# A change to a kernel

A Trainium2 kernel in raw Bass. Each change is traced through the code before it is run; then its result is given, and at the end why.

## The inputs

From the reference program:

~~~python
D_MODEL = 1024
BATCH = 1
SEQ = 512
DEPTH = 1
PLE_DIM = 256
EPS = 1e-6
GLA_HEADS = 4
GLA_DK = D_MODEL // 2 // GLA_HEADS
GLA_DV = D_MODEL // GLA_HEADS
GLA_RANK = 16
GLA_TAU = 16.0
GLA_CHUNK = 64
GLA_QK_W = GLA_HEADS * GLA_DK
GLA_V_W = GLA_HEADS * GLA_DV
ATT_GROUPS = ((128, 1), (512, 4), (2048, 16))
ATT_HEADS_PER_GROUP = 4
ATT_HEAD_DIM = 128
N_ATT_GROUPS = len(ATT_GROUPS)
N_ATT_HEADS = N_ATT_GROUPS * ATT_HEADS_PER_GROUP
ATT_W = ATT_HEADS_PER_GROUP * ATT_HEAD_DIM
ATT_BLOCK = 128
REL_BUCKETS = 32
REL_MAX_DIST = 2048
D_FF = 4 * D_MODEL
NEG_INF = -1e30
SPLIT_SIZES = (GLA_QK_W, GLA_QK_W, GLA_V_W, GLA_V_W, GLA_RANK,
               N_ATT_GROUPS * 3 * ATT_W, 2 * D_MODEL)
IN_COLS = sum(SPLIT_SIZES)
DEPTH_2 = 2
CHUNK = 64
A_HEADS = 4
A_WIDTH = D_MODEL
A_HEAD_DIM = A_WIDTH // A_HEADS
CONV_WIDTH = 4
B_HEADS = 8
B_WIDTH = D_MODEL
B_HEAD_DIM = B_WIDTH // B_HEADS
SB_BLOCK = 128
POOL_WINDOWS = (2, 4, 8, 16)
C_GROUPS = len(POOL_WINDOWS)
def setup_inputs(seed=0):
    out = dict(first_inputs(seed))
    for name, value in second_inputs(seed + 1).items():
        if name != "x":
            out[name + "_2"] = value
    return out
def setup_inputs(seed=0):
    import zlib
    import numpy as np
    out = dict(_drawn_inputs(seed))
    spreads = {}
    factors = {'ln1': 2.82,
     'b_a': 2.754,
     'gla_gn': 5.937,
     'ln3': 200.0,
     'post_norm_g_2': 2.889,
     'bias_i_2': 64.0,
     'head_norm_g_2': 4.201,
     'ln2': 7.067,
     'p': 3.075,
     'w_pp': 3.098,
     'w_pg': 4.45}
    for name, (base, spread) in spreads.items():
        noise = np.random.default_rng([zlib.crc32(name.encode()), seed]).standard_normal(out[name].shape)
        drawn = base * np.exp(spread * noise) if base else spread * noise
        out[name] = __import__('jax').numpy.asarray(drawn.astype(out[name].dtype))
    for name, factor in factors.items():
        out[name] = (out[name] * factor).astype(out[name].dtype)
    return out
~~~

## The kernel

This version passes the check below. Parts that the changes do not touch are left out, as marked.

~~~python
from contextlib import ExitStack
import numpy as np
import concourse.bass as bass
from concourse import mybir
F32 = mybir.dt.float32
F32R = mybir.dt.float32r
U32 = mybir.dt.uint32
ACT = mybir.ActivationFunctionType
ALU = mybir.AluOpType
AX = mybir.AxisListType.X
P = 128
SEQ = 512
MT = SEQ // P
D = 1024
KD = D // P
NCOL = 512
RING = 8
EPS = 1e-6
NEG = -1e30
GLA_HEADS, GLA_DK, GLA_DV, GLA_RANK, GLA_TAU, CHUNK = 4, 128, 256, 16, 16.0, 64
NCH = SEQ // CHUNK
ATT_HEADS, HD = 4, 128
ATT_GROUPS = ((128, 1), (512, 4), (2048, 16))
REL_BUCKETS, REL_MAX_DIST = 32, 2048
D_FF, PLE = 4 * D, 256
LSTM_HEADS, LSTM_HD, CONV = 4, 256, 4
SB_HEADS = 8
POOL_WINDOWS = (2, 4, 8, 16)
POOL_PAD = 16
# ... lines 30 to 32 left out
KEYS = (2 * P, P, P)
def bucket_one_hot():
    out = np.zeros((REL_BUCKETS + 1, sum(DIAG)), np.float32)
    half = REL_BUCKETS // 2
# ... lines 37 to 59 left out
    def slab(name, w, col, row=0, rows=D, banks=MT):
        slabs.append(Slab(name, [w[row + k * P:row + (k + 1) * P, col:col + NCOL] for k in range(rows // P)], banks))
# ... lines 62 to 113 left out
    for half in range(2):
# ... lines 115 to 132 left out
    for half in range(2):
        for i in range(2):
            slab(f"odd_out{half}", W["w_out_c_2"], i * NCOL, row=half * D)
    first = bank0 = used0 = 0
    filled = [0] * 4
    for at, s in enumerate(slabs):
        s.at, s.first, s.bank0, s.used0, s.end = at, first, bank0, used0, bank0 + s.banks
# ... lines 140 to 148 left out
def two_blocks(nc, W, out):
    slabs = plan_slabs(W)
    by_name = {}
# ... lines 152 to 156 left out
    with ctx:
        def sb(name, shape, dt=F32):
            return ctx.enter_context(nc.sbuf_tensor(name, shape, dt))
        def sem(name):
            return ctx.enter_context(nc.semaphore(name))
# ... lines 162 to 173 left out
        ident = sb("ident", [P, P])
# ... lines 175 to 177 left out
        before_neg = sb("before_neg", [P, P])
        sel = sb("sel", [LSTM_HEADS, LSTM_HEADS, P])
# ... lines 180 to 186 stand in the diff
        att_coef = sb("att_coef", [P, 48])
        decay = sb("decay", [P, 32])
# ... lines 189 to 192 left out
        lstm_b = sb("lstm_b", [LSTM_HEADS, 2])
        edges = sb("edges", [P, len(POOL_WINDOWS), POOL_PAD])
        proj = ctx.enter_context(nc.psum_tensor("proj", [P, 4, 512], F32))
        work = ctx.enter_context(nc.psum_tensor("work", [P, 4, 512], F32))
        def view(at, *shape):
            n = int(np.prod(shape))
            assert at + n <= ARENA, (at, shape)
            v = arena[:, at:at + n]
            names = "abc"[:len(shape)]
            if len(shape) == 1:
                return v
            return v.rearrange(f"p ({' '.join(names)}) -> p {' '.join(names)}", **{c: k for c, k in zip(names, shape)})
        aux1_hi = nc.alloc_sbuf_tensor_at("aux1_hi", [P, 4, SEQ], F32R, offset=arena_at + 4 * AUX1_AT)
        aux1_lo = nc.alloc_sbuf_tensor_at("aux1_lo", [P, 4, SEQ], F32R, offset=arena_at + 4 * (AUX1_AT + 4 * SEQ))
# ... lines 207 to 214 stand in the diff
        gla_v = view(12288, MT, D)
        gate_l1, gate_min = view(12288, 4, SEQ), view(14336, 4, SEQ)
        gla_state = view(16384, 2, GLA_HEADS, GLA_DV)
        reset, w_a2, gla_a = view(18432, SEQ), view(18944, SEQ), view(19456, SEQ)
        gla_att = view(18432, 4, SEQ)
        bias = [view(20480, 4, KEYS[0]), view(21504, 4, KEYS[1]), view(22016, 4, KEYS[2])]
# ... lines 221 to 229 left out
        ple_pp, ple_in, ple_sig = view(0, MT, D), view(4096, MT, PLE), view(5120, 2, SEQ)
        ln_f_row = view(8192, D)
# ... lines 232 to 239 left out
        lstm_h, gate_tmp = view(4096, MT, D), view(17408, 2, SEQ)
        sb_q, sb_k = [view(8192, 4, SEQ), view(4096, 4, SEQ)], [view(10240, 4, SEQ), view(6144, 4, SEQ)]
# ... lines 242 to 248 stand in the diff
        pool_raw, pool_sum, pooled = view(8192, 2, PADDED), view(9248, 2, PADDED), view(10304, 2, SEQ)
        diag_dram = [nc.dram_tensor(f"bias_diag{g}", (4, P * DIAG[g]), F32, kind="Internal") for g in range(3)]
        LN1, LN2, LN3, PRE, GN, HN, BA, PS, CONV_AT = 0, 8, 16, 24, 40, 48, 56, 60, 76
        params_loaded, x_loaded = sem("params_loaded"), sem("x_loaded")
# ... lines 253 to 256 left out
        proj_full, proj_free = sem("proj_full"), sem("proj_free")
        act_hi_ready, act_ready = sem("act_hi_ready"), sem("act_ready")
        aux_hi_ready, aux_ready = sem("aux_hi_ready"), sem("aux_ready")
        turned = sem("turned")
        vec_step, act_step, pool_step = sem("vec_step"), sem("act_step"), sem("pool_step")
        cols_full, cols_ready = sem("cols_full"), sem("cols_ready")
# ... lines 263 to 269 stand in the diff
        ktok_full, ktok_ready = sem("ktok_full"), sem("ktok_ready")
        gla_att_full, gla_att_ready = sem("gla_att_full"), sem("gla_att_ready")
        gla_upd_full, gla_state_ready = sem("gla_upd_full"), sem("gla_state_ready")
        gla_o_full, gla_o_copied, gla_gated = sem("gla_o_full"), sem("gla_o_copied"), sem("gla_gated")
# ... lines 274 to 276 left out
        p_scaled, pt_full, pv_done, att_o_copied = sem("p_scaled"), sem("pt_full"), sem("pv_done"), sem("att_o_copied")
# ... lines 278 to 280 left out
        ple_loaded, ple_done = sem("ple_loaded"), sem("ple_done")
# ... lines 282 to 287 left out
        lstm_kt_ready, lstm_upd_full, lstm_c_ready = sem("lstm_kt_ready"), sem("lstm_upd_full"), sem("lstm_c_ready")
        lstm_gated, ya_ready = sem("lstm_gated"), sem("ya_ready")
        sb_z_full, sb_abs, sb_l1, sb_t, sb_a = sem("sb_z_full"), sem("sb_abs"), sem("sb_l1"), sem("sb_t"), sem("sb_a")
        sb_at_full, sb_at_ready, sb_o_full, sb_o_copied = sem("sb_at_full"), sem("sb_at_ready"), sem("sb_o_full"), sem("sb_o_copied")
        yb_ready, post_loaded = sem("yb_ready"), sem("post_loaded")
# ... lines 293 to 300 left out
        ACT_AT = counted([("ln1", 8), ("gla", 8), ("mix", 8), ("ln2", 8), ("ln3", 8), ("pre0", 8), ("yb", 8),
                          ("pre1", 8), ("mixa", 8)])
        AUX_AT = counted([("att", 4), ("mlp", 4 * (D_FF // NCOL)), ("p", 2), ("ya", 8), ("pool", 16), ("mixb", 8)])
        TURN_AT = counted([("ln1", 8), ("gla", 8), ("ln2", 8), ("p", 2), ("ln3", 8), ("pre0", 8), ("ya", 8), ("yb", 8),
                           ("pre1", 8)])
# ... lines 306 to 311 stand in the diff
            hi, lo = (aux0_hi, aux0_lo) if tile < 4 else (aux1_hi, aux1_lo)
# ... lines 313 to 334 left out
        @block.sync
# ... lines 336 to 341 stand in the diff
                sp.dma_start(w_raw[:, b % RING, :] if len(src.shape) == 2 else
                             w_raw[:, b % RING, :].rearrange("p (k c) -> p k c", c=P), src)\
                  .then_inc(raw_loaded[b % RING], 16)
# ... lines 345 to 377 left out
            def step(ins):
                steps[0] += 1
                ins.then_inc(pool_step, 1)
                pool.wait_ge(pool_step, steps[0])
# ... lines 382 to 408 left out
        def _(act):
            steps = [0]
            def step(ins):
                steps[0] += 1
                ins.then_inc(act_step, 1)
                act.wait_ge(act_step, steps[0])
# ... lines 415 to 420 left out
            def prepare(end_):
                while prepared[0] < end_:
                    w_hi_of(prepared[0])
                    prepared[0] += 1
            def ahead(s):
                until = s
# ... lines 427 to 433 stand in the diff
            def fill_hi(pair, base, n, turn=None, gain=None, src=None, ready=None, after=0):
                if after:
                    act.wait_ge(proj_full, after)
                sem_, tile = (act_hi_ready, tile_of(pair)) if pair == "act" else (aux_hi_ready, tile_of(pair))
                for k in range(n):
                    hi, _ = tile(k)
                    if turn is not None:
                        act.wait_ge(turned, turn + k + 1)
                        if gain is None:
                            act.copy(hi, work[:, k % 4, :]).then_inc(sem_, 1)
                        else:
                            act.activation(hi, work[:, k % 4, :], ACT.Copy, scale=cols[:, gain + k:gain + k + 1])\
                               .then_inc(sem_, 1)
# ... lines 447 to 480 stand in the diff
            fill_hi("act", ACT_AT["ln1"], KD, turn=TURN_AT["ln1"], gain=LN1)
            ahead(a_slab)
# ... lines 483 to 514 left out
            for m in range(MT):
                for b in range(2):
# ... lines 517 to 524 stand in the diff
                for m in range(MT):
                    if n >= 2:
                        act.wait_ge(gla_gated, n - 1)
                    act.activation(gla_silu[:, n % 2, :], bank(s, m), ACT.Silu).then_inc(proj_free, 1)
# ... lines 529 to 566 left out
            for i, s in enumerate(by_name["mix_gate"]):
                ahead(s)
                for c in range(4):
                    act.activation(mix[:, 4 * i + c, :], bank(s, c), ACT.Sigmoid).then_inc(proj_free, 1)
            fill_hi("aux0", AUX_AT["att"], 4, src=att_o, ready=(att_o_copied, lambda k: k + 1))
            fill_hi("act", ACT_AT["gla"], KD, turn=TURN_AT["gla"], gain=GN, after=end("mix_gate"))
# ... lines 573 to 584 stand in the diff
                    act.wait_ge(proj_full, full + (c + 1))
                    if n0 + c >= 2:
                        act.wait_ge(squared, n + (c - 1))
                        act.wait_ge(aux_hi_ready, AUX_AT["mlp"] + n + (c - 1))
# ... lines 589 to 597 left out
            with act.Fori(0, LOOP_TURNS) as i:
# ... lines 599 to 616 left out
                for t in range(2):
                    up = LOOP_SLABS[3 * t]
                    loop_hi(KD)
                    loop_hi(4)
# ... lines 621 to 635 stand in the diff
                ahead(s)
                for m in range(MT):
                    if n >= 2:
# ... lines 639 to 648 stand in the diff
            act.wait_ge(lstm_f_ready, 1)
            step(act.activation(row["l1"], row["f"], ACT.Abs))
            step(act.activation(row["l1"], row["l1"], ACT.Exp, scale=-1.0))
            act.activation(row["l1"], row["l1"], ACT.Ln, bias=1.0).then_inc(lstm_l1, 1)
# ... lines 653 to 676 left out
            for s in by_name["lstm_o"]:
                ahead(s)
                for m in range(MT):
                    if n >= 2:
                        act.wait_ge(lstm_gated, n - 1)
# ... lines 682 to 689 stand in the diff
                for m in range(MT):
                    if n >= 2:
                        act.wait_ge(ya_ready, n - 1)
                    act.activation(gate_tmp[:, n % 2, :], bank(s, m), ACT.Silu).then_inc(proj_free, 1)
# ... lines 694 to 746 left out
            act.wait_ge(yb_ready, 2 * MT)
            for r in range(2):
# ... lines 749 to 760 stand in the diff
                for c in range(4):
                    act.activation(odd_z[:, 4 * i + c, :], bank(s, c), ACT.Silu).then_inc(proj_free, 1)
# ... lines 763 to 780 left out
            fill_hi("act", ACT_AT["mixa"], KD, src=odd_z, after=end("pool_in"),
                    ready=(proj_free, lambda k: by_name["pool_mix"][k // 4].bank0 + k % 4 + 1))
            for s in by_name["odd_out0"]:
# ... lines 784 to 793 stand in the diff
            def step(ins):
                steps[0] += 1
                ins.then_inc(vec_step, 1)
                vec.wait_ge(vec_step, steps[0])
            def bank(s, c):
                vec.wait_ge(proj_full, s.bank0 + c + 1)
                return proj[:, s.phys(c), :]
            def fill_lo(pair, base, n, turn=False, gain=None, src=None):
                hi_sem, sem_ = (act_hi_ready, act_ready) if pair == "act" else (aux_hi_ready, aux_ready)
                for k in range(n):
                    hi, lo = tile_of(pair)(k)
                    vec.wait_ge(hi_sem, base + k + 1)
                    v = work[:, k % 4, :] if turn else src[:, k, :]
                    if gain is None:
                        vec.tensor_tensor(lo, v, hi.bitcast(F32), ALU.subtract).then_inc(sem_, 1)
# ... lines 809 to 821 stand in the diff
                    vec.tensor_tensor(xm, xm, bank(s, m), ALU.add).then_inc(proj_free, 1)
            vec.wait_ge(params_loaded, 16 * 15)
# ... lines 824 to 839 left out
            vec.tensor_copy(gla_a[0:GLA_RANK, :], bank(by_name["gla_a"][0], 0)[0:GLA_RANK, :]).then_inc(proj_free, 1)
# ... lines 841 to 871 left out
            for n in range(NCH - 1):
                for h in range(GLA_HEADS):
# ... lines 874 to 879 left out
                    else:
# ... lines 881 to 887 stand in the diff
                    vec.wait_ge(proj_free, s.bank0 + m + 1)
# ... lines 889 to 1003 left out
            with vec.Fori(0, LOOP_TURNS) as turn:
                for t in range(2):
                    up, d0, d1 = LOOP_SLABS[3 * t:3 * t + 3]
# ... lines 1007 to 1015 stand in the diff
            for i, s in enumerate(by_name["ple_gate"]):
                for m in range(MT):
                    vec.wait_ge(proj_free, s.bank0 + m + 1)
                    g_ = ple_sig[:, n % 2, :]
# ... lines 1020 to 1032 stand in the diff
            vec.tensor_scalar(row["f"], bank(by_name["lstm_f"][0], 0)[0:H, :], lstm_b[:, 1:2], None, ALU.add)\
# ... lines 1034 to 1125 left out
            for i, s in enumerate(by_name["lstm_o"]):
                for m in range(MT):
                    vec.wait_ge(proj_free, s.bank0 + m + 1)
# ... lines 1129 to 1135 stand in the diff
                    vec.wait_ge(proj_free, s.bank0 + m + 1)
# ... lines 1137 to 1198 left out
            def layer_out(name, first, second):
                if name == "post0":
                    fill_lo("act", ACT_AT["yb"], KD, turn=True)
                else:
                    for i, s in enumerate(by_name[first]):
                        for m in range(MT):
# ... lines 1205 to 1222 stand in the diff
            step(vec.memset(pool_sum[:, :, 0:POOL_PAD], 0.0))
            n = 0
            def pool_lo_of(n):
                vec.wait_ge(aux_hi_ready, AUX_AT["pool"] + n + 1)
# ... lines 1227 to 1260 left out
        def _(pe):
# ... lines 1262 to 1269 left out
            def slab_block(s, j, kind, pair, k, tokens, wait_bank):
# ... lines 1271 to 1273 left out
                for c in range(4):
# ... lines 1275 to 1278 left out
                    a, b = ((hi[:, t], lo[:, t]), (wh, wl)) if kind == "tokens" else ((wh[:, f], wl[:, f]), (hi, lo))
                    ins = three(proj[:, c, :], *a, *b, j == 0, j == s.n - 1)
# ... lines 1281 to 1288 stand in the diff
                    def wait_bank(c):
# ... lines 1290 to 1297 stand in the diff
                    pe.wait_ge(proj_free, s0.bank0)
                if ready:
                    pe.wait_ge(ready[0], ready[1] + KD)
                with pe.Fori(0, len(ss)) as i:
                    for j in range(s0.n):
# ... lines 1303 to 1309 stand in the diff
                        pe.wait_ge(proj_free, s.need[0])
# ... lines 1311 to 1332 stand in the diff
            pe.wait_ge(params_loaded, 16 * 15)
            pe.transpose(work[:, 0, 0:CONV_AT], rows1[0:CONV_AT, :], ident[0:CONV_AT, 0:CONV_AT])
            pe.transpose(work[:, 0, P:P + 64], rows2[0:64, :], ident[0:64, 0:64]).then_inc(cols_full, 1)
            pe.wait_ge(rel_ready, 1)
            for n in range(12):
# ... lines 1338 to 1340 left out
                pe.matmul(work[:, 1 + n % 3, 0:DIAG[g]], rel_wide[0:REL_BUCKETS + 1, 4 * g + h, :],
                          one_hot[0:REL_BUCKETS + 1, DIAG_AT[g]:DIAG_AT[g] + DIAG[g]], start=True, stop=True)\
# ... lines 1343 to 1350 stand in the diff
                  .then_inc(gate_full, 1)
            slab(by_name["gla_q"][0], "features")
# ... lines 1353 to 1462 left out
            pe.wait_ge(proj_free, end("att_v2"))
            probs_turned(0)
            for u in range(12):
                if u + 1 < 12:
# ... lines 1467 to 1485 stand in the diff
                for at, s in enumerate(LOOP_SLABS):
                    t = at // 3
                    for j in range(s.n):
                        pe.wait_ge(lo_ready, i * LOOP_BLOCKS + (s.first + j + 1))
                        if at % 3:
# ... lines 1491 to 1505 stand in the diff
            pe.wait_ge(lstm_exps, 4)
            pe.wait_ge(act_ready, ACT_AT["pre0"] + KD)
# ... lines 1508 to 1545 left out
            for m in range(MT):
# ... lines 1547 to 1551 left out
                for half in range(2):
                    n = 2 * m + half
                    rows = slice(half * CHUNK, (half + 1) * CHUNK)
                    for h in range(H):
# ... lines 1556 to 1563 left out
                        if n < NCH - 1:
                            for kk in range(2):
                                hk = 2 * h + kk
                                if 8 * n + hk >= 4:
                                    pe.wait_ge(lstm_c_ready, 8 * n + hk - 3)
                                pe.matmul(work[:, hk % 4, 0:LSTM_HD + 1], k_wa[rows, m, h * LSTM_HD + kk * P:h * LSTM_HD + (kk + 1) * P],
# ... lines 1570 to 1577 stand in the diff
            def scores(u):
                half, h, nk = u // 16, u % 16 // MT, (u % MT + 1) * P
                if u % 16 == 0:
                    pe.wait_ge(proj_free, by_name["sb_k"][half].end)
# ... lines 1582 to 1603 left out
            for i in range(SB_STEPS):
# ... lines 1605 to 1611 left out
                if 1 <= i <= SB_UNITS:
# ... lines 1613 to 1622 stand in the diff
                if g + 1 < len(POOL_WINDOWS):
# ... lines 1624 to 1652 left out
~~~

## The check

Each version is built for the chip and then run in the instruction-level simulator with its race detector on. The run must end, and the outputs must be finite and agree with the reference within bounds. A version can fail by a data race, a semaphore race, a deadlock, NaN or inf, wrong values, a read of memory that it has not written, or a refusal by the build. The simulator fills memory that was never written with NaN and refuses most reads of bytes that still belong to an earlier tile.

## Change 1, to the kernel above

~~~diff
--- before.py
+++ after.py
@@ -180,7 +180,9 @@
         cols = sb("cols", [P, 140])
         eps_col, one_col = sb("eps_col", [P, 1]), sb("one_col", [P, 1])
         stat = sb("stat", [P, 16])
+        root = sb("root", [P, 16])
         rstd = sb("rstd", [P, 16])
+        scale = sb("scale", [P, MT])
         att_negmax = sb("att_negmax", [P, 48])
         att_sum = sb("att_sum", [P, 48])
         att_tmp = sb("att_tmp", [P, 48])
@@ -207,8 +209,8 @@
         rows1, rows2 = view(0, P), view(P, P)
         rel_rows, rel_wide = view(2 * P, 12), view(512, 12, P)
         one_hot, diag_stage = view(2048, sum(DIAG)), view(4096, 4 * sum(DIAG))
-        xs = view(12288, MT, D)
-        squares = view(12288, MT * D)
+        squares = view(12288, 16, NCOL)
+        root_diag = view(12288, MT, P)
         gla_o = view(0, MT, D)
         q_dec, k_in, k_out = view(4096, 4, SEQ), view(6144, 4, SEQ), view(8192, 4, SEQ)
         gla_b, k_tok = view(10240, 4, SEQ), view(10240, 4, SEQ)
@@ -242,7 +244,7 @@
         sb_v, sb_o = [view(12288, MT, SEQ), view(14336, MT, SEQ)], view(0, MT, D)
         sb_l, sb_at = view(16384, 2, SEQ), view(17408, 2, SEQ)
         sb_gate = view(12288, MT, SEQ)
-        y = view(8192, MT, D)
+        y, y_gain = view(8192, MT, D), view(0, MT, D)
         post_row = [view(16384, D), view(17408, D)]
         odd_z = view(0, 16, SEQ)
         PADDED = POOL_PAD + SEQ
@@ -263,7 +265,9 @@
         rel_ready, diag_full, diag_copied = sem("rel_ready"), sem("diag_full"), sem("diag_copied")
         diag_spilled = [sem(f"diag_spilled{g}") for g in range(3)]
         bias_loaded = sem("bias_loaded")
+        sums_ready, sums_added = sem("sums_ready"), sem("sums_added")
         root_ready, scaled = sem("root_ready"), sem("scaled")
+        x_gain_ready, scale_ready, y_added = sem("x_gain_ready"), sem("scale_ready"), sem("y_added")
         x_final = sem("x_final")
         gate_full, gate_l1_ready, gate_done = sem("gate_full"), sem("gate_l1_ready"), sem("gate_done")
         gla_exp, gla_rest = sem("gla_exp"), sem("gla_rest")
@@ -306,6 +310,7 @@
         NORM = {name: n for n, name in enumerate(("ln1", "ln2", "ln3", "pre0", "pre1"))}
         ROOT_AT = {name: n + 1 for n, name in enumerate(
             ("ln1", "gla", "ln2", "ln3", "ln_f", "pre0", "lstm", "post0", "pre1", "post1"))}
+        SUMS_AT = {name: n + 1 for n, name in enumerate(("ln1", "ln2", "ln3", "ln_f", "post0", "pre1", "post1"))}
         def end(name, which=-1):
             return by_name[name][which].end
         def aux(tile):
@@ -336,6 +341,23 @@
         def _(sp):
             for m in range(MT):
                 sp.dma_start(x[:, m, :], W["x"][0, m * P:(m + 1) * P, :]).then_inc(x_loaded, 16)
+            loads = [(rows1[LN1:LN1 + 8, :], W["ln1"].rearrange("a (k p) -> (a k) p", p=P)),
+                     (rows1[LN2:LN2 + 8, :], W["ln2"].rearrange("a (k p) -> (a k) p", p=P)),
+                     (rows1[LN3:LN3 + 8, :], W["ln3"].rearrange("a (k p) -> (a k) p", p=P)),
+                     (rows1[PRE:PRE + 16, :], W["pre_norm_g_2"].rearrange("a (k p) -> (a k) p", p=P)),
+                     (rows1[GN:GN + 8, :], W["gla_gn"].rearrange("a (k p) -> (a k) p", p=P)),
+                     (rows1[HN:HN + 8, :], W["head_norm_g_2"].rearrange("a (k p) -> (a k) p", p=P)),
+                     (rows1[BA:BA + 4, :], W["b_a"].rearrange("a (k p) -> (a k) p", p=P)),
+                     (rows1[PS:PS + 16, :], W["pool_scale_2"].rearrange("a (k p) -> (a k) p", p=P)),
+                     (rows2[0:64, :], W["conv_qk_2"].rearrange("t (k p) -> (t k) p", p=P)),
+                     (rel_rows[0:REL_BUCKETS, :], W["rel_bias"]),
+                     (one_hot[0:REL_BUCKETS + 1, :], W["bucket_one_hot"]),
+                     (w_a2[0:GLA_RANK, :], W["w_a2"]),
+                     (lstm_b[:, 0:1], W["bias_i_2"].rearrange("a h -> h a")),
+                     (lstm_b[:, 1:2], W["bias_f_2"].rearrange("a h -> h a")),
+                     (edges[:], bass.AP(W["pool_edges"].tensor, 0, [[0, P], [POOL_PAD, 4], [1, POOL_PAD]]))]
+            for dst, src in loads:
+                sp.dma_start(dst, src).then_inc(params_loaded, 16)
             def load(b, src):
                 if b >= RING:
                     sp.wait_ge(lo_ready, b - RING + 1)
@@ -427,7 +449,7 @@
                 while until.at + 1 < len(slabs) and (until is s or until.n == 0):
                     until = slabs[until.at + 1]
                 prepare(s.first + s.n)
-                prepare(until.first + max(until.n - 2, 0))
+                prepare(min(until.first + until.n, s.first + s.n + RING - 2))
             def bank(s, c):
                 act.wait_ge(proj_full, s.bank0 + c + 1)
                 return proj[:, s.phys(c), :]
@@ -447,34 +469,37 @@
                     else:
                         act.wait_ge(ready[0], ready[1](k))
                         act.copy(hi, src[:, k, :]).then_inc(sem_, 1)
-            def roots(name, src, n_rows, width):
-                for r in range(n_rows):
-                    s_ = src(r)
-                    ins = act.activation(squares[:, r * width:(r + 1) * width], s_, ACT.Square, accum_out=stat[:, r:r + 1])
-                    if r == n_rows - 1:
-                        step(ins)
-                act.activation(stat[:, 0:n_rows], stat[:, 0:n_rows], ACT.Sqrt, bias=eps_col[:, 0:1],
-                               scale=1.0 / width).then_inc(root_ready, 1)
-            loads = [(rows1[LN1:LN1 + 8, :], W["ln1"].rearrange("a (k p) -> (a k) p", p=P)),
-                     (rows1[LN2:LN2 + 8, :], W["ln2"].rearrange("a (k p) -> (a k) p", p=P)),
-                     (rows1[LN3:LN3 + 8, :], W["ln3"].rearrange("a (k p) -> (a k) p", p=P)),
-                     (rows1[PRE:PRE + 16, :], W["pre_norm_g_2"].rearrange("a (k p) -> (a k) p", p=P)),
-                     (rows1[GN:GN + 8, :], W["gla_gn"].rearrange("a (k p) -> (a k) p", p=P)),
-                     (rows1[HN:HN + 8, :], W["head_norm_g_2"].rearrange("a (k p) -> (a k) p", p=P)),
-                     (rows1[BA:BA + 4, :], W["b_a"].rearrange("a (k p) -> (a k) p", p=P)),
-                     (rows1[PS:PS + 16, :], W["pool_scale_2"].rearrange("a (k p) -> (a k) p", p=P)),
-                     (rows2[0:64, :], W["conv_qk_2"].rearrange("t (k p) -> (t k) p", p=P)),
-                     (rel_rows[0:REL_BUCKETS, :], W["rel_bias"]),
-                     (one_hot[0:REL_BUCKETS + 1, :], W["bucket_one_hot"]),
-                     (w_a2[0:GLA_RANK, :], W["w_a2"]),
-                     (lstm_b[:, 0:1], W["bias_i_2"].rearrange("a h -> h a")),
-                     (lstm_b[:, 1:2], W["bias_f_2"].rearrange("a h -> h a")),
-                     (edges[:], bass.AP(W["pool_edges"].tensor, 0, [[0, P], [POOL_PAD, 4], [1, POOL_PAD]]))]
-            for dst, src in loads:
-                act.dma_start(dst, src).then_inc(params_loaded, 16)
+            def head_roots(src):
+                act.preload_act_table_set("sqrt_and_others")
+                width = D // 4
+                for r in range(16):
+                    sq_ = squares[:, r // 2, (r % 2) * width:(r % 2 + 1) * width]
+                    ins = act.activation(sq_, src(r), ACT.Square, accum_out=stat[:, r:r + 1])
+                step(ins)
+                act.activation(root[:], stat[:], ACT.Sqrt, bias=eps_col[:, 0:1], scale=1.0 / width).then_inc(root_ready, 1)
+            def sum_squares(src, m, half, what=0):
+                col = (what * 2 + half) * MT + m
+                return act.activation(squares[:, col, :], src[:, m, half * NCOL:(half + 1) * NCOL], ACT.Square,
+                                      accum_out=stat[:, col:col + 1])
+            def halves_squared(src, half, ready):
+                for m in range(MT):
+                    act.wait_ge(ready[0], ready[1] + m + 1)
+                    ins = sum_squares(src, m, half)
+                return ins
+            def token_roots(name):
+                act.wait_ge(sums_added, SUMS_AT[name])
+                act.activation(root[:, 0:MT], stat[:, 0:MT], ACT.Sqrt, bias=eps_col[:, 0:1], scale=1.0 / D)\
+                   .then_inc(root_ready, 1)
+            def sqrt_table():
+                act.preload_act_table_set("sqrt_and_others")
             act.wait_ge(consts_ready, 1)
             act.wait_ge(x_loaded, 16 * MT)
-            roots("ln1", lambda r: x[:, r, :], MT, D)
+            sqrt_table()
+            for half in range(2):
+                for m in range(MT):
+                    ins = sum_squares(x, m, half)
+            ins.then_inc(sums_ready, 1)
+            token_roots("ln1")
             a_slab = by_name["gla_a"][0]
             prepare(a_slab.first + a_slab.n)
             act.wait_ge(cols_ready, 1)
@@ -517,8 +542,7 @@
                     act.wait_ge(gla_o_full, 2 * m + b + 1)
                     act.copy(gla_o[:, m, b * 512:(b + 1) * 512], work[:, b, :]).then_inc(gla_o_copied, 1)
             act.wait_ge(gla_o_copied, 2 * MT)
-            roots("gla", lambda r: gla_o[:, r // GLA_HEADS, (r % GLA_HEADS) * GLA_DV:(r % GLA_HEADS + 1) * GLA_DV],
-                  MT * GLA_HEADS, GLA_DV)
+            head_roots(lambda r: gla_o[:, r // GLA_HEADS, (r % GLA_HEADS) * GLA_DV:(r % GLA_HEADS + 1) * GLA_DV])
             n = 0
             for s in by_name["gla_r"]:
                 ahead(s)
@@ -573,12 +597,15 @@
             for s in by_name["gla_out"] + by_name["att_out"]:
                 ahead(s)
             fill_hi("act", ACT_AT["mix"], KD, src=mix, ready=(mix_ready, lambda k: k + 1), after=end("gla_out"))
-            for s in by_name["mix_out"]:
-                ahead(s)
-            act.wait_ge(proj_free, end("mix_out"))
+            mixes = by_name["mix_out"]
+            ahead(mixes[0])
+            sqrt_table()
+            halves_squared(x, 0, (proj_free, mixes[0].bank0))
+            ahead(mixes[1])
+            halves_squared(x, 1, (proj_free, mixes[1].bank0)).then_inc(sums_ready, 1)
+            token_roots("ln2")
             act.dma_start(ple_in, W["p"][0, 0].rearrange("(m p) c -> p m c", p=P)).then_inc(ple_loaded, 16)
             act.dma_start(ln_f_row, bass.AP(W["ln_f"].tensor, 0, [[0, P], [1, D]])).then_inc(ple_loaded, 16)
-            roots("ln2", lambda r: x[:, r, :], MT, D)
             fill_hi("act", ACT_AT["ln2"], KD, turn=TURN_AT["ln2"], gain=LN2, after=end("mix_out"))
             def mlp_turned(full, n, par, n0):
                 for c in range(4):
@@ -621,15 +648,17 @@
                     mlp_turned(i * LOOP_BANKS + up.bank0, i * 8 + 4 * (2 + t), t, 8)
                     loop_hi(4)
             prepared[0] += LOOP_TURNS * LOOP_BLOCKS
-            down_end = end("mlp_down")
+            fill_hi("aux0", AUX_AT["p"], 2, turn=TURN_AT["p"])
+            ahead(downs[-2])
+            sqrt_table()
+            halves_squared(x, 0, (proj_free, downs[-2].bank0))
             ahead(downs[-1])
-            fill_hi("aux0", AUX_AT["p"], 2, turn=TURN_AT["p"], after=end("mlp_up"))
+            halves_squared(x, 1, (proj_free, downs[-1].bank0)).then_inc(sums_ready, 1)
+            token_roots("ln3")
             for i, s in enumerate(by_name["ple_p"]):
                 ahead(s)
                 for m in range(MT):
                     act.copy(ple_pp[:, m, i * NCOL:(i + 1) * NCOL], bank(s, m)).then_inc(proj_free, 1)
-            act.wait_ge(proj_free, down_end)
-            roots("ln3", lambda r: x[:, r, :], MT, D)
             fill_hi("act", ACT_AT["ln3"], KD, turn=TURN_AT["ln3"], gain=LN3, after=end("mlp_up"))
             n = 0
             for s in by_name["ple_gate"]:
@@ -639,10 +668,18 @@
                         act.wait_ge(ple_done, n - 1)
                     act.activation(ple_sig[:, n % 2, :], bank(s, m), ACT.Sigmoid).then_inc(proj_free, 1)
                     n += 1
-            act.wait_ge(ple_done, 2 * MT)
-            roots("ln_f", lambda r: x[:, r, :], MT, D)
-            act.wait_ge(x_final, MT)
-            roots("pre0", lambda r: x[:, r, :], MT, D)
+                    if s is by_name["ple_gate"][1] and m == MT - 1:
+                        sqrt_table()
+                for m in range(MT):
+                    half = by_name["ple_gate"].index(s)
+                    act.wait_ge(ple_done, half * MT + m + 1)
+                    sum_squares(x, m, half)
+                    act.wait_ge(x_gain_ready, half * MT + m + 1)
+                    ins = sum_squares(ple_pp, m, half, what=1)
+            ins.then_inc(sums_ready, 1)
+            token_roots("ln_f")
+            act.wait_ge(scale_ready, 1)
+            act.activation(root[:, MT:2 * MT], scale[:], ACT.Sqrt, bias=eps_col[:, 0:1], scale=1.0 / D).then_inc(root_ready, 1)
             fill_hi("act", ACT_AT["pre0"], KD, turn=TURN_AT["pre0"], gain=PRE, after=end("ple_gate"))
             ahead(by_name["lstm_i"][0])
             ahead(by_name["lstm_f"][0])
@@ -682,8 +719,7 @@
                     act.activation(gate_tmp[:, n % 2, :], bank(s, m), ACT.Sigmoid).then_inc(proj_free, 1)
                     n += 1
             act.wait_ge(lstm_gated, 2 * MT)
-            roots("lstm", lambda r: lstm_h[:, r // LSTM_HEADS, (r % LSTM_HEADS) * LSTM_HD:(r % LSTM_HEADS + 1) * LSTM_HD],
-                  MT * LSTM_HEADS, LSTM_HD)
+            head_roots(lambda r: lstm_h[:, r // LSTM_HEADS, (r % LSTM_HEADS) * LSTM_HD:(r % LSTM_HEADS + 1) * LSTM_HD])
             n = 0
             for s in by_name["lstm_z"]:
                 ahead(s)
@@ -749,12 +785,20 @@
                 act.dma_start(post_row[r], bass.AP(W["post_norm_g_2"].tensor, r * D, [[0, P], [1, D]]))\
                    .then_inc(post_loaded, 16)
             fill_hi("act", ACT_AT["yb"], KD, turn=TURN_AT["yb"], after=end("sb_z"))
-            for s in by_name["even_out1"]:
-                ahead(s)
-            act.wait_ge(proj_free, end("even_out1"))
-            roots("post0", lambda r: y[:, r, :], MT, D)
-            act.wait_ge(x_final, 2 * MT)
-            roots("pre1", lambda r: x[:, r, :], MT, D)
+            def layer_squared(second):
+                for i, s in enumerate(by_name[second]):
+                    ahead(s)
+                    sqrt_table()
+                    ins = halves_squared(y, i, (proj_free, s.bank0))
+                ins.then_inc(sums_ready, 1)
+            layer_squared("even_out1")
+            token_roots("post0")
+            for m in range(MT):
+                act.wait_ge(x_final, MT + m + 1)
+                for half in range(2):
+                    ins = sum_squares(x, m, half)
+            ins.then_inc(sums_ready, 1)
+            token_roots("pre1")
             fill_hi("act", ACT_AT["pre1"], KD, turn=TURN_AT["pre1"], gain=PRE + 8, after=end("even_out1"))
             for i, s in enumerate(by_name["odd_z"]):
                 ahead(s)
@@ -784,10 +828,8 @@
                 ahead(s)
             fill_hi("aux", AUX_AT["mixb"], KD, src=odd_z[:, KD:2 * KD, :], after=end("pool_mix"),
                     ready=(proj_free, lambda k: by_name["pool_mix"][2 + k // 4].bank0 + k % 4 + 1))
-            for s in by_name["odd_out1"]:
-                ahead(s)
-            act.wait_ge(proj_free, end("odd_out1"))
-            roots("post1", lambda r: y[:, r, :], MT, D)
+            layer_squared("odd_out1")
+            token_roots("post1")
         @block.vector
         def _(vec):
             steps = [0]
@@ -809,13 +851,20 @@
                     else:
                         vec.scalar_tensor_tensor(lo, v, cols[:, gain + k:gain + k + 1], hi.bitcast(F32),
                                                  ALU.mult, ALU.subtract).then_inc(sem_, 1)
-            def scales(name, n):
+            def head_scales(name):
                 vec.wait_ge(root_ready, ROOT_AT[name])
-                step(vec.reciprocal(rstd[:, 0:n], stat[:, 0:n]))
+                step(vec.reciprocal(rstd[:], root[:]))
+            def token_scales(name):
+                vec.wait_ge(sums_ready, SUMS_AT[name])
+                vec.tensor_tensor(stat[:, 0:MT], stat[:, 0:MT], stat[:, MT:2 * MT], ALU.add).then_inc(sums_added, 1)
+                vec.wait_ge(root_ready, ROOT_AT[name])
+                step(vec.reciprocal(rstd[:, 0:MT], root[:, 0:MT]))
+            def diagonals(by):
+                for m in range(MT):
+                    vec.tensor_scalar(root_diag[:, m, :], ident[:], by[:, m:m + 1], None, ALU.mult).then_inc(scaled, 1)
             def scaled_tokens(name):
-                scales(name, MT)
-                for m in range(MT):
-                    vec.tensor_scalar(xs[:, m, :], x[:, m, :], rstd[:, m:m + 1], None, ALU.mult).then_inc(scaled, 1)
+                token_scales(name)
+                diagonals(rstd)
             def add_to_x(s, i):
                 for m in range(MT):
                     xm = x[:, m, i * NCOL:(i + 1) * NCOL]
@@ -881,7 +930,7 @@
                         vec.wait_ge(gla_state_ready, 4 * (n - 1) + h + 1)
                         vec.scalar_tensor_tensor(new, gla_state[:, n % 2, h, :], decay[:, h * NCH + n:h * NCH + n + 1],
                                                  upd, ALU.mult, ALU.add).then_inc(gla_state_ready, 1)
-            scales("gla", MT * GLA_HEADS)
+            head_scales("gla")
             n = 0
             for i, s in enumerate(by_name["gla_r"]):
                 for m in range(MT):
@@ -1007,9 +1056,9 @@
                     mlp_rest(turn * LOOP_BANKS + up.bank0, turn * 8 + 4 * (2 + t), t, 8)
                     mlp_add(turn * LOOP_BANKS + d0.bank0, 0)
                     mlp_add(turn * LOOP_BANKS + d1.bank0, 1)
+            fill_lo("aux0", AUX_AT["p"], 2, turn=True)
             for i in range(2):
                 mlp_add(downs[-2 + i].bank0, i)
-            fill_lo("aux0", AUX_AT["p"], 2, turn=True)
             scaled_tokens("ln3")
             fill_lo("act", ACT_AT["ln3"], KD, turn=True, gain=LN3)
             n = 0
@@ -1020,13 +1069,21 @@
                     xm = x[:, m, i * NCOL:(i + 1) * NCOL]
                     step(vec.tensor_tensor(g_, g_, ple_pp[:, m, i * NCOL:(i + 1) * NCOL], ALU.mult))
                     vec.tensor_tensor(xm, xm, g_, ALU.add).then_inc(ple_done, 1)
+                    vec.wait_ge(ple_done, n + 1)
+                    vec.tensor_tensor(ple_pp[:, m, i * NCOL:(i + 1) * NCOL], xm, ln_f_row[:, i * NCOL:(i + 1) * NCOL], ALU.mult)\
+                       .then_inc(x_gain_ready, 1)
                     n += 1
-            scales("ln_f", MT)
+            vec.wait_ge(sums_ready, SUMS_AT["ln_f"])
+            step(vec.tensor_tensor(stat[:, 2 * MT:3 * MT], stat[:, 2 * MT:3 * MT], stat[:, 3 * MT:4 * MT], ALU.add))
+            token_scales("ln_f")
+            step(vec.tensor_tensor(scale[:], stat[:, 2 * MT:3 * MT], rstd[:, 0:MT], ALU.mult))
+            vec.tensor_tensor(scale[:], scale[:], rstd[:, 0:MT], ALU.mult).then_inc(scale_ready, 1)
+            vec.wait_ge(root_ready, ROOT_AT["pre0"])
+            step(vec.reciprocal(rstd[:, MT:2 * MT], root[:, MT:2 * MT]))
+            step(vec.tensor_tensor(rstd[:, MT:2 * MT], rstd[:, MT:2 * MT], rstd[:, 0:MT], ALU.mult))
+            diagonals(rstd[:, MT:2 * MT])
             for m in range(MT):
-                vec.scalar_tensor_tensor(x[:, m, :], x[:, m, :], rstd[:, m:m + 1], ln_f_row, ALU.mult, ALU.mult)\
-                   .then_inc(x_final, 1)
-            vec.wait_ge(x_final, MT)
-            scaled_tokens("pre0")
+                vec.tensor_scalar(x[:, m, :], ple_pp[:, m, :], rstd[:, m:m + 1], None, ALU.mult).then_inc(x_final, 1)
             fill_lo("act", ACT_AT["pre0"], KD, turn=True, gain=PRE)
             H = LSTM_HEADS
             vec.tensor_scalar(row["i"], bank(by_name["lstm_i"][0], 0)[0:H, :], lstm_b[:, 0:1], None, ALU.add).then_inc(proj_free, 1)
@@ -1129,7 +1186,7 @@
                     h_ = lstm_h[:, m, i * NCOL:(i + 1) * NCOL]
                     vec.tensor_tensor(h_, h_, gate_tmp[:, n % 2, :], ALU.mult).then_inc(lstm_gated, 1)
                     n += 1
-            scales("lstm", MT * H)
+            head_scales("lstm")
             n = 0
             for i, s in enumerate(by_name["lstm_z"]):
                 for m in range(MT):
@@ -1205,18 +1262,21 @@
                             vec.tensor_copy(y[:, m, i * NCOL:(i + 1) * NCOL], bank(s, m)).then_inc(proj_free, 1)
                     fill_lo("aux", AUX_AT["mixb"], KD, src=odd_z[:, KD:2 * KD, :])
                 vec.wait_ge(proj_free, end(first))
+                vec.wait_ge(post_loaded, 32)
                 for i, s in enumerate(by_name[second]):
+                    part = slice(i * NCOL, (i + 1) * NCOL)
                     for m in range(MT):
-                        ym = y[:, m, i * NCOL:(i + 1) * NCOL]
-                        vec.tensor_tensor(ym, ym, bank(s, m), ALU.add).then_inc(proj_free, 1)
-                scales(name, MT)
-                vec.wait_ge(post_loaded, 32)
-                for m in range(MT):
-                    step(vec.scalar_tensor_tensor(y[:, m, :], y[:, m, :], rstd[:, m:m + 1],
-                                                  post_row[0 if name == "post0" else 1], ALU.mult, ALU.mult))
-                    vec.tensor_tensor(x[:, m, :], x[:, m, :], y[:, m, :], ALU.add).then_inc(x_final, 1)
+                        vec.tensor_tensor(y[:, m, part], y[:, m, part], bank(s, m), ALU.add).then_inc(proj_free, 1)
+                    for m in range(MT):
+                        vec.wait_ge(proj_free, s.bank0 + m + 1)
+                        ins = vec.tensor_tensor(y_gain[:, m, part], y[:, m, part],
+                                                post_row[0 if name == "post0" else 1][:, part], ALU.mult)
+                step(ins)
+                token_scales(name)
+                for m in range(MT):
+                    vec.scalar_tensor_tensor(x[:, m, :], y_gain[:, m, :], rstd[:, m:m + 1], x[:, m, :], ALU.mult, ALU.add)\
+                       .then_inc(x_final, 1)
             layer_out("post0", "even_out0", "even_out1")
-            vec.wait_ge(x_final, 2 * MT)
             scaled_tokens("pre1")
             fill_lo("act", ACT_AT["pre1"], KD, turn=True, gain=PRE + 8)
             step(vec.memset(pool_raw[:, :, 0:POOL_PAD], 0.0))
@@ -1281,8 +1341,10 @@
                     if j == s.n - 1:
                         ins.then_inc(proj_full, 1)
                 ins if j == s.n - 1 else ins.then_inc(block_used, 1)
-            def slab(s, kind, pair="act", ready=None, tokens=natural, k0=0):
+            def slab(s, kind, pair="act", ready=None, tokens=natural, k0=0, before=None):
                 for j in range(s.n):
+                    if before:
+                        before(j)
                     pe.wait_ge(lo_ready, s.first + j + 1)
                     if ready:
                         pe.wait_ge(ready[0], ready[1] + k0 + j + 1)
@@ -1290,8 +1352,8 @@
                         if s.need[c]:
                             pe.wait_ge(proj_free, s.need[c])
                     slab_block(s, j, kind, pair, k0 + j, tokens, wait_bank)
-            def slabs_of(name, kind, pair="act", ready=None):
-                ss = by_name[name]
+            def slabs_of(name, kind, pair="act", ready=None, skip=0):
+                ss = by_name[name][skip:]
                 s0 = ss[0]
                 assert s0.n == RING
                 if slabs[s0.at - 1].banks != 4:
@@ -1303,7 +1365,7 @@
                         pe.wait_ge(lo_ready, i * s0.n + (s0.first + j + 1))
                         slab_block(s0, j, kind, pair, j, natural,
                                    lambda c: pe.wait_ge(proj_free, i * 4 + (s0.bank0 + c - 3)))
-            def narrow_slab(s, phys, ready=None):
+            def narrow_slab(s, phys, ready=None, before=None):
                 for j in range(s.n):
                     pe.wait_ge(lo_ready, s.first + j + 1)
                     if j == 0 and s.need[0]:
@@ -1311,22 +1373,32 @@
                     slot = (s.first + j) % RING
                     for kk in range(4):
                         k = 4 * j + kk
+                        if before:
+                            before(k)
                         if ready:
                             pe.wait_ge(ready[0], ready[1] + k + 1)
                         f = slice(kk * P, (kk + 1) * P)
                         ins = three(proj[:, phys, :], w_hi[:, slot, f], w_lo[:, slot, f], act_hi[:, k, :], act_lo[:, k, :],
                                     k == 0, k == KD - 1)
                     ins.then_inc(proj_full if j == s.n - 1 else block_used, 1)
-            def turn(src, n, ready_sem, base, m_ready):
-                m_ready()
-                for k in range(n):
-                    if k >= 4:
-                        pe.wait_ge(ready_sem, base + k - 3)
-                    for m in range(MT):
-                        ins = pe.transpose(work[:, k % 4, m * P:(m + 1) * P], src[:, m, k * P:(k + 1) * P], ident[:])
-                    ins.then_inc(turned, 1)
-            def turn_norm(name):
-                turn(xs, KD, act_ready, ACT_AT[name], lambda: pe.wait_ge(scaled, MT * (NORM[name] + 1)))
+            def turn_tile(src, k, ready_sem, base, by_root=False):
+                if k >= 4:
+                    pe.wait_ge(ready_sem, base + k - 3)
+                for m in range(MT):
+                    o_, i_ = work[:, k % 4, m * P:(m + 1) * P], src[:, m, k * P:(k + 1) * P]
+                    ins = pe.matmul(o_, i_, root_diag[:, m, :], start=True, stop=True) if by_root else \
+                        pe.transpose(o_, i_, ident[:])
+                ins.then_inc(turned, 1)
+            def ahead_of(tile):
+                def before(k):
+                    for t in range(0 if k == 0 else k + 2, min(k + 3, KD)):
+                        tile(t)
+                return before
+            def turn(src, ready_sem, base):
+                return ahead_of(lambda k: turn_tile(src, k, ready_sem, base))
+            def turn_norm(name, src=x):
+                pe.wait_ge(scaled, MT * (NORM[name] + 1))
+                return ahead_of(lambda k: turn_tile(src, k, act_ready, ACT_AT[name], by_root=True))
             def ready_act(name):
                 return act_ready, ACT_AT[name]
             pe.wait_ge(consts_ready, 1)
@@ -1343,8 +1415,7 @@
                   .then_inc(diag_full, 1)
             pe.wait_ge(cols_ready, 1)
             pe.wait_ge(diag_copied, 12)
-            turn_norm("ln1")
-            narrow_slab(by_name["gla_a"][0], 0, ready=ready_act("ln1"))
+            narrow_slab(by_name["gla_a"][0], 0, ready=ready_act("ln1"), before=turn_norm("ln1"))
             pe.wait_ge(proj_free, 1)
             for h in range(GLA_HEADS):
                 pe.matmul(work[:, h, :], w_a2[0:GLA_RANK, h * P:(h + 1) * P], gla_a[0:GLA_RANK, :], start=True, stop=True)\
@@ -1467,19 +1538,20 @@
                     probs_turned(u + 1)
                 values_weighted(u)
             slabs_of("mix_gate", "features")
-            turn(gla_o, KD, act_ready, ACT_AT["gla"], lambda: (pe.wait_ge(gla_gated, 2 * MT), pe.wait_ge(att_o_copied, 4)))
-            slabs_of("gla_out", "features", ready=ready_act("gla"))
+            pe.wait_ge(gla_gated, 2 * MT)
+            pe.wait_ge(att_o_copied, ATT_HEADS)
+            slab(by_name["gla_out"][0], "features", ready=ready_act("gla"), before=turn(gla_o, act_ready, ACT_AT["gla"]))
+            slab(by_name["gla_out"][1], "features")
             for s in by_name["att_out"]:
                 slab(s, "features", pair="aux0", ready=(aux_ready, AUX_AT["att"]))
             s = by_name["mix_out"][0]
             slab(s, "tokens", ready=ready_act("mix"))
             slab(by_name["mix_out"][1], "tokens")
-            turn_norm("ln2")
             ups, downs = by_name["mlp_up"], by_name["mlp_down"]
             def down_pair(g):
                 for i in range(2):
                     slab(downs[2 * g + i], "tokens", pair=f"aux{g % 2}", ready=(aux_ready, AUX_AT["mlp"] + 4 * g))
-            slab(ups[0], "features", ready=ready_act("ln2"))
+            slab(ups[0], "features", ready=ready_act("ln2"), before=turn_norm("ln2"))
             slab(ups[1], "features")
             down_pair(0)
             with pe.Fori(0, LOOP_TURNS) as i:
@@ -1491,15 +1563,16 @@
                             pe.wait_ge(aux_ready, i * 8 + (AUX_AT["mlp"] + 4 * (1 + t) + j + 1))
                         slab_block(s, j, "tokens" if at % 3 else "features", f"aux{(1 + t) % 2}" if at % 3 else "act", j,
                                    natural, lambda c: pe.wait_ge(proj_free, i * LOOP_BANKS + s.need[c]))
+            pe.wait_ge(ple_loaded, 32)
+            for k in range(PLE // P):
+                turn_tile(ple_in, k, aux_ready, AUX_AT["p"])
             down_pair(D_FF // NCOL - 1)
-            turn(ple_in, 2, aux_ready, AUX_AT["p"], lambda: pe.wait_ge(ple_loaded, 32))
             for s in by_name["ple_p"]:
                 slab(s, "tokens", pair="aux0", ready=(aux_ready, AUX_AT["p"]))
             pe.wait_ge(aux_ready, AUX_AT["p"] + 2)
-            turn_norm("ln3")
-            slabs_of("ple_gate", "tokens", ready=ready_act("ln3"))
-            turn_norm("pre0")
-            narrow_slab(by_name["lstm_i"][0], 0, ready=ready_act("pre0"))
+            slab(by_name["ple_gate"][0], "tokens", ready=ready_act("ln3"), before=turn_norm("ln3"))
+            slab(by_name["ple_gate"][1], "tokens")
+            narrow_slab(by_name["lstm_i"][0], 0, ready=ready_act("pre0"), before=turn_norm("pre0", ple_pp))
             narrow_slab(by_name["lstm_f"][0], 1)
             H = LSTM_HEADS
             slabs_of("lstm_q", "features")
@@ -1570,8 +1643,9 @@
                                           va[rows, m, h, :], start=True, stop=True).then_inc(lstm_upd_full, 1)
             slabs_of("lstm_o", "tokens")
             slabs_of("lstm_z", "tokens")
-            turn(lstm_h, KD, aux_ready, AUX_AT["ya"], lambda: (pe.wait_ge(ya_ready, 2 * MT), pe.wait_ge(lstm_c_ready, 8 * (NCH - 1))))
-            slab(by_name["sb_q"][0], "features")
+            pe.wait_ge(ya_ready, 2 * MT)
+            pe.wait_ge(lstm_c_ready, 8 * (NCH - 1))
+            slab(by_name["sb_q"][0], "features", before=turn(lstm_h, aux_ready, AUX_AT["ya"]))
             slab(by_name["sb_k"][0], "features")
             slab(by_name["sb_v"][0], "tokens")
             pe.wait_ge(aux_ready, AUX_AT["ya"] + KD)
@@ -1613,10 +1687,11 @@
                     weights_turned(i - 1)
                 if i >= 2:
                     values(i - 2)
-            turn(sb_o, KD, act_ready, ACT_AT["yb"], lambda: (pe.wait_ge(yb_ready, 2 * MT), pe.wait_ge(sb_o_copied, 32)))
-            slabs_of("even_out1", "tokens", ready=ready_act("yb"))
-            turn_norm("pre1")
-            slabs_of("odd_z", "features", ready=ready_act("pre1"))
+            pe.wait_ge(yb_ready, 2 * MT)
+            slab(by_name["even_out1"][0], "tokens", ready=ready_act("yb"), before=turn(sb_o, act_ready, ACT_AT["yb"]))
+            slab(by_name["even_out1"][1], "tokens")
+            slab(by_name["odd_z"][0], "features", ready=ready_act("pre1"), before=turn_norm("pre1"))
+            slabs_of("odd_z", "features", skip=1)
             ins_, mixes = by_name["pool_in"], by_name["pool_mix"]
             slab(ins_[0], "features")
             for g in range(len(POOL_WINDOWS)):
~~~

### Trace

**Step 1. The diff in order.**
- New SBUF `root` [P,16] and `scale` [P,4]: 80 bytes per partition.
- `xs` removed. `squares` is 16 tiles of 512 at 12288..20480; `root_diag` is 12288..12800; `y_gain` is 0..4096.
- New semaphores `sums_ready`, `sums_added`, `x_gain_ready`, `scale_ready`, `y_added`; new table `SUMS_AT`.
- Fifteen parameter DMAs move from act to sp.
- `ahead` gets a new bound.
- `roots` becomes `head_roots`, `sum_squares`, `halves_squared`, `token_roots`, with table preloads.
- Act: squares taken per half in mix_out, the last downs, ple_gate and layer_out; the `p` fill moves ahead of the last downs.
- Vector: halves added, diagonals built, the ln_f gain product kept in `ple_pp`, `y_gain` formed.
- PE: normalised turns become matmuls by `root_diag`, interleaved with slabs through `before`; `slabs_of` gets `skip`.

**Step 2. Parameters.** Each DMA still adds 16 to `params_loaded`, and there are fifteen. Vector and PE both wait `16 * 15`, the full total, so which queue issues them does not matter. The destinations are disjoint from `x`, and ln1's squares end at 16384, below `w_a2` at 18944.

**Step 3. Semaphore counts.** `sums_ready` is incremented for ln1, ln2, ln3, ln_f, post0, pre1, post1: 1 to 7, matching `SUMS_AT`. `sums_added` comes once per `token_scales`, in the same order. `root_ready` runs ln1 1, gla 2, ln2 3, ln3 4, ln_f 5, pre0 6, lstm 7, post0 8, pre1 9, post1 10, matching `ROOT_AT`. `scaled` receives four per norm, and `NORM` has five names. `y_added` is never used, which is harmless.

**Step 4. Stat columns.** `col = (what * 2 + half) * MT + m`. With what=0 the columns are 0..3 and 4..7; vector adds them into 0..3. With what=1 they are 8..11 and 12..15; the extra ln_f add uses exactly those. Does act read the sum early? It waits `sums_added`. Does act overwrite `stat` while vector reads it? For ln_f the extra add is stepped before `sums_added`; the next stat write is the lstm one, much later. For pre1, act first waits `x_final`, which follows vector's post0 use of `stat`.

**Step 5. Is `root_diag` safe over `squares` tile 0?** Vector writes it only after `sums_ready`, attached to act's last square; the act queue is strict FIFO. For pre0 the diagonals follow the ln_f squares, and act's pre0 step touches only `root` 4..7. PE reads `root_diag` until tile 7 has turned, and act's next square follows a fill that waits for all eight `turned`. Closed.

**Step 6. Turn arithmetic.** `matmul(o_, x block, root_diag[:, m, :])` computes block.T @ diag: out[feature, token] = x[token, feature] * r[token]. Both operands are fp32 in SBUF, the output is 128 columns of one bank, and each group starts and stops alone. A later start clears bits, not data, so columns already turned survive.

**Step 7. Pre0 mathematics.** `ple_pp` becomes x*ln_f. `scale` = sum((x*ln_f)^2)*rstd², and root = sqrt(scale/D+eps). The diagonal is rstd/root applied to x*ln_f, which is the second norm of the final x. Each dependent small vector operation is stepped or waits. `ln_f_row` is read earlier now; PE waited `ple_loaded` 32 before the ple slabs, and vector is behind those slabs through act's `proj_free`.

**Step 8. Interleaved turns.** `before(0)` turns 0, 1, 2; `before(1)` turns 3; `before(2)` turns 4, waiting for ready base+1; `before(5)` turns 7; `before(6)` and `before(7)` turn nothing. Can this deadlock against act, whose fill comes before the next `ahead`? Tile 7 comes at j=5 before that block's `lo_ready` wait, so blocks 0..4 suffice. The previous `ahead` leaves six: min(first+8, end+6). For `lstm_i` (n=2), tile 7 at k=5 needs both blocks. The old bound gave 0; the new one gives min(2, 6)=2 from `ahead(ple_gate[1])`. For ln1, `prepare(a_slab.first + a_slab.n)` gives both. Closed.

**Step 9. Does the new bound over-prepare?** The furthest block is end+5, whose ring slot belonged to end-3, inside `s` for n=8, as with the old n-2. For n=4 followed by n=4 the furthest is end+3, needing end-5, which lies before `s`. For the last slab `until` stays `s`. The code carrying the pre-loop offset is left out; an 8-block successor gives six either way.

**Step 10. The `p` fill.** PE turns `ple_in` after the loop, so pair 6's reads of aux0 precede it on PE, and act waits `turned`. Vector does `fill_lo` before the last `mlp_add`, so PE's `down_pair(7)` cannot starve it. Work banks 0 and 1 were drained when `ups[0]` waited for act_ready. No cycle is seen.

**Step 11. Early squares.** Half 0 of x is read after `proj_free >= bank0 + m + 1`, while vector adds half 1: disjoint columns. The squares go to 12288..14336 while PE still reads aux1 for `downs[-1]`. `AUX1_AT` is left out, so this overlap cannot be fully closed. The sb views fill 0..18432, and 4096 words of aux1 fit above that. The ln_f squares reach 20480, but PE has finished `downs[-1]` by then.

**Step 12. `x` and `ple_pp` lifetimes.** PE now reads `x` for ln1, ln2, ln3 and pre1. Vector next writes x after `proj_full` of a slab whose last block follows tile 7. In pre0 PE reads `ple_pp` while vector rewrites x, a separate buffer. Writers of lstm data at 0..4096 in the left-out lines cannot be checked.

**Step 13. `y_gain`.** In post0 it covers `sb_o`; PE's turns precede the end of `even_out1[0]`, and vector writes only after that slab's banks. In post1 it covers `odd_z[0:8]`, consumed by mixa before `odd_out0`. `y` is read after its own `proj_free` wait. `post_row` starts at 16384, where squares tiles 0..7 end. `step(ins)` covers the products before the final operation.

**Step 14. lstm_h turn and `skip`.** The turns of `lstm_h` at 4096 end at j=5 of `sb_q[0]`; its banks are read only after j=7. PE waits for `ya` before using the work banks again. `slabs_of("odd_z", skip=1)` starts from `odd_z[1]`; its predecessor has four banks, and the wait `s0.bank0 + c - 3` is the same formula.

**Step 15. Weighing.** No fault is established. The riskiest access is `root_diag` over `squares`, closed by `vec.wait_ge(sums_ready, SUMS_AT[name])`. The remaining risk lies in arena neighbours in the left-out lines and in the table preload call, on which the Trainium skill does not say anything. The forecast is a pass.

Verdict before the run: it passes the check (chance of passing: 80 in 100).

### Result

The version passed the check.

## Why change 1 passed

A near version deadlocked:

~~~text
DeadlockException: Deadlock detected!
simulate(): machine quiescent with 26 timeline(s) still parked — deadlock:
  core 0 I-11291: parked on SemWait { wait: SyncWait { sync_type: semaphore, id: 112, ant_name: Some("lo_ready"), wait_mode: sem_ge_imm, wait_value: Some(343), wait_reg: None }, receive_overhead_ns: 12 }
  core 0 I-1506: parked on SemWait { wait: SyncWait { sync_type: semaphore, id: 111, ant_name: Some("hi_ready"), wait_mode: sem_ge_reg, wait_value: None, wait_reg: Some("Pool_tmp_1503") }, receive_overhead_ns: 35 }
[cut]
~~~

From that version to this one:

~~~diff
--- before.py
+++ after.py
@@ -450,5 +450,5 @@
                     until = slabs[until.at + 1]
                 prepare(s.first + s.n)
-                prepare(until.first + max(until.n - 2, 0))
+                prepare(min(until.first + until.n, s.first + s.n + RING - 2))
             def bank(s, c):
                 act.wait_ge(proj_full, s.bank0 + c + 1)
~~~

The easiest place to break is `lstm_i`, a two-block slab. PE now runs `narrow_slab(by_name["lstm_i"][0], 0, ready=ready_act("pre0"), before=turn_norm("pre0", ple_pp))`. It waits `lo_ready` at `s.first + j + 1` before `before(k)` turns any tile, and tile 7 comes at k=5, in block j=1. Act's `fill_hi("act", ACT_AT["pre0"], ...)` waits for all eight `turned` and stands before `ahead(by_name["lstm_i"][0])`. Both blocks must therefore be prepared by `ahead(ple_gate[1])`.

The line `prepare(min(until.first + until.n, s.first + s.n + RING - 2))` does this: min(2, 6) = 2 blocks past the end. The near version's `max(until.n - 2, 0)` gives 0. PE would wait for the block, act for `turned`, and act is what prepares the block. That fits the message: a wait on `lo_ready` 343, and a Pool wait on `hi_ready`. That 343 is `lstm_i`'s first block is likely; the message does not name the slab and its `first` is not printed. Eight-block slabs get six under either bound, enough for tile 7 at j=5. `gla_a` has its own `prepare`.

The deciding rule, that a wait must not depend on work its own waiter's partner issues only behind a wait for something the waiter does later, comes from the code and the message. No chip run is shown.

The trace in hindsight. The forecast was right. Step 8 decided it: it ran the turns by hand, put tile 7 at k=5 for `lstm_i`, said this "needs both blocks", and recounted the old bound as 0 and the new as 2. The near run agrees. Step 9 bounded the other side, no over-preparing of the ring. Step 11 rested on `AUX1_AT`, Step 9 on the loop offset, and Step 12 on lstm writers, all in left-out lines; the pass settles these for the simulator only. It also settles the doubt in Step 15 about the table preload being accepted.

To carry over. When producer work such as the turns moves inside a consumer's block loop, count for each slab size, the shortest above all, how many blocks the other engine has prepared before it waits on that work.
